# A change to a kernel

A Trainium2 kernel in raw Bass. Each change is traced through the code before it is run; then its result is given, and at the end why.

## The inputs

From the reference program:

~~~python
D_MODEL = 1024
BATCH = 1
SEQ = 256
DEPTH = 2
D_POOL = D_MODEL // 2
POOL_WINDOWS = (2, 4, 8, 16)
N_POOL_GROUPS = len(POOL_WINDOWS)
POOL_GROUP = D_POOL // N_POOL_GROUPS
D_ATTN = D_MODEL // 2
HEAD_DIM = 64
N_HEADS = D_ATTN // HEAD_DIM
DILATED_PATTERNS = ((128, 1), (512, 4), (2048, 16))
Q_BLOCK = 128
D_IN = D_POOL + 3 * D_ATTN
D_FF = 2816
N_EXPERTS = 8
TOP_K = 2
D_FF_EXPERT = 3584
EPS = 1e-6
N_DENSE = (DEPTH + 1) // 2
N_MOE = DEPTH // 2
D_MIX = D_MODEL
N_HEADS_A = 4
N_HEADS_B = 4
N_HEADS_C = D_MIX // HEAD_DIM - N_HEADS_A - N_HEADS_B
ROPE_DIM = HEAD_DIM // 4
ROPE_THETA = 500000.0
MOBA_BLOCK = 256
MOBA_TOPK = 3
DSA_TOPK = 256
IDX_HEADS = 8
IDX_DIM = 64
N_MOD = 9
RMS_EPS = 1e-6
NEG = -1e30
D_IN_2 = sum(SPLIT_SIZES)
_drawn_inputs = setup_inputs
def setup_inputs(seed=0):
    out = dict(first_inputs(seed))
    for name, value in second_inputs(seed + 1).items():
        if name != "x":
            out[name + "_2"] = value
    return out
def setup_inputs(seed=0):
    import zlib
    import numpy as np
    out = dict(_drawn_inputs(seed))
    spreads = {}
    factors = {'b_ada_2': 2.671, 'norm_g_2': 2.771, 'qk_g_2': 8.0, 'out_g_2': 4.263}
    for name, (base, spread) in spreads.items():
        noise = np.random.default_rng([zlib.crc32(name.encode()), seed]).standard_normal(out[name].shape)
        drawn = base * np.exp(spread * noise) if base else spread * noise
        out[name] = __import__('jax').numpy.asarray(drawn.astype(out[name].dtype))
    for name, factor in factors.items():
        out[name] = (out[name] * factor).astype(out[name].dtype)
    return out
~~~

## The kernel

This version passes the check below. Parts that the changes do not touch are left out, as marked.

~~~python
from contextlib import ExitStack
import concourse.bass as bass
import numpy as np
from concourse import mybir
P = 128
T = 256
D = 1024
KB = D // P
TT = T // P
D_FF = 2816
D_FFX = 3584
NE = 8
IDX = 8
NS = 4
TILE = 3072
FB = TILE // KB // P
COLS = FB * P
HD = 64
# ... lines 19 to 28 left out
IN1_F, IN1_V = 4, (256, 256)
# ... lines 30 to 35 left out
QKV_DST = (4, 5, 8, 9, None, None, None, None, 6, 7, 10, 11)
F_ORDER = (8, 9, 10, 11, 12, 0, 1, 2, 3, 4, 5, 6, 7, 13, 17, 14, 18, 15, 19, 16, 20)
# ... lines 38 to 41 left out
FX = D_FFX // P
# ... lines 43 to 50 left out
FFN_STAGE = (2, 5, 6, 9, 10, 13)
MOE_STAGE = 5
HEADS = {0: 0, 1: 2, 2: 3, 5: 6, 6: 7, 7: 9, 8: 10, 9: 11, 10: 13}
HEAD_AT = {n: i for i, n in enumerate(HEADS)}
# ... lines 55 to 61 stand in the diff
SPLIT_INPUTS = ["n0", "c0", "n1", "n2", "c1", "n5", "n6", "c2", "n7", "n8", "n9", "c3", "n10"]
Y_STAGE = (1, 2, 4, 5, 6, 8, 9, 10, 12, 13)
CONST = {}
_at = 0
for _n, _w in (("ident", P), ("headmean", P), ("rot", P), ("after", P),
# ... lines 67 to 80 left out
def build(nc, x_in, wstream, astream, crow, wpool, wrouter, vectors, consts, out):
# ... lines 82 to 87 left out
    with ctx:
        def sb(name, shape, dtype=fp32):
            return ctx.enter_context(nc.sbuf_tensor(name, shape, dtype))
        def sem(name):
            return ctx.enter_context(nc.semaphore(name))
# ... lines 93 to 95 left out
        xT = sb("xT", [P, KB, T])
        hT = sb("hT", [P, KB, T])
        cat = hT
        a_parts = sb("a_parts", [P, 2, KB, T], fp32r)
        a_hi, a_lo = a_parts[:, 0], a_parts[:, 1]
        sq = sb("sq", [P, KB, T])
        proj = sb("proj", [P, 21, T])
# ... lines 103 to 105 left out
        vtok = sb("vtok", [P, TT, 1032])
# ... lines 107 to 110 left out
        st_l = two_heads(proj[:, 8:11, :].rearrange("p k t -> p (k t)"), 0), two_heads(spare, 0)
        sm2 = (sm, sq[:, 4:8, :])
        pT = sb("pT", [P, 4, TT, P])
        small = sb("small", [P, 64])
        rope_t = branch[:, 0:4 * T].rearrange("p (i b t) -> p i b t", i=2, b=2)
        o_sq = sq[:, 0:2, :], proj[:, 6:8, :]
# ... lines 117 to 122 stand in the diff
                st_d[:, 0, 1])
        st_a = two_heads(sm[:, :, :].rearrange("p k t -> p (k t)"), 0), two_heads(spare, 3 * T)
        norm_s = pT[:, 0:2, :, :].rearrange("p a k t -> p a (k t)")
        sg, hid = sm[:, 0:2, :], sm[:, 2:4, :]
        hid_hi = sb("hid_hi", [P, 2, T], fp32r)
        hid_lo = sb("hid_lo", [P, 2, T], fp32r)
        ytok = proj[:, 0:2 * NE, :].rearrange("p (t j k) c -> p t j (k c)", t=TT, j=2)
        diag, gate = proj[:, 2 * NE, :], proj[:, 2 * NE + 1, :]
# ... lines 131 to 157 left out
        ones = sb("ones", [P, P])
# ... lines 159 to 162 left out
        def C(name):
            a, w = CONST[name]
            return cst[:, a:a + w]
        def V(name, i=0, n=None):
            a, w = VEC[name]
            return vec[:, a + i:a + i + (n or 1)]
        ps = ctx.enter_context(nc.psum_tensor("ps", [P, 8, 512], fp32))
        Y = ps[:, 0:4, :].rearrange("p b (h t) -> p (b h) t", h=2)
        SS = ps[:, 6, :]
# ... lines 172 to 176 left out
        hi_ready = sem("hi_ready")
        split_ready = sem("split_ready")
        split_used = sem("split_used")
        ah_ready = sem("ah_ready")
        as_ready = sem("as_ready")
# ... lines 182 to 189 left out
        x_ready = sem("x_ready")
# ... lines 191 to 201 left out
        head_hi = sem("head_hi")
        head_lo = sem("head_lo")
        y_done = sem("y_done")
        norm_root = sem("norm_root")
        normed = sem("normed")
        h_ready = sem("h_ready")
# ... lines 208 to 212 left out
        in_ready = sem("in_ready")
        in_copied = sem("in_copied")
# ... lines 215 to 222 left out
        pt_ready = sem("pt_ready")
        pt_copied = sem("pt_copied")
# ... lines 225 to 287 left out
        qsq_ready = sem("qsq_ready")
        qss_ready = sem("qss_ready")
# ... lines 290 to 295 stand in the diff
        rope_ready = sem("rope_ready")
        il_ready = sem("il_ready")
# ... lines 298 to 325 left out
        UP = 2 * KB * P
# ... lines 327 to 332 left out
        UNITS_BEFORE = [0]
# ... lines 334 to 340 left out
        for tiles in IN_TILES:
            units = []
            for i, (kind, j) in enumerate(tiles):
                n = FB if kind == "f" else TT
                units += [(i, kind, FB * j + b if kind == "f" else (j, b), b == n - 1) for b in range(n)]
            UNITS.append(units)
        def unit_bank(m, n):
            if m < 2:
                return n if n < 4 else 4 + n % 2
            return n % 4 if m < 2 or n < 19 else n % 2
        def bank_free(m, n):
            if n >= (4 if m < 2 else 19):
                return UNITS_BEFORE[m] + n - 1
            return max(UNITS_BEFORE[m] + n - 3, 1)
        def tile_half(stage, i, h):
            w = 2 * D if stage in IN_STAGE[:2] and i >= IN1_F else TILE
            return h * w // 2, (h + 1) * w // 2
# ... lines 358 to 370 left out
        def wait_unit(engine, m, u):
            i, last = unit_tile(m, u)
            if last:
                engine.wait_ge(split_used, i + 1)
            else:
                engine.wait_ge(in_ready, not_last[m, u])
# ... lines 377 to 388 left out
        def index_bank(i):
            return 4 + i % 4
# ... lines 391 to 402 stand in the diff
        done = 0
        for stage in Y_STAGE:
            if stage == MOE_STAGE:
                continue
            for k in range(KB):
                last = k == KB - 1 or (stage not in FFN_STAGE and k % FB == FB - 1)
# ... lines 409 to 413 left out
        def _(sp):
# ... lines 415 to 425 left out
            def load(i, up, down):
                s = i % NS
                if up:
                    sp.dma_start(ring[:, s, 0:UP], tile(i, 0, UP)).then_inc(tile_in[s], 16)
                if down:
                    sp.dma_start(ring[:, s, UP:TILE], tile(i, UP, TILE)).then_inc(down_in[s], 16)
            def up_free(i):
# ... lines 433 to 435 left out
                elif stage in FFN_STAGE:
                    sp.wait_ge(split_ready, 2 * SPLITS[stage] + up_part(i - STARTS[stage]) + 1)
# ... lines 438 to 440 left out
            sp.dma_start(xT[:, :, :], x_in).then_inc(x_loaded, 16)
            for i in range(2):
                load(i, True, True)
            for dst, src in ((cst[:, :], consts), (wp[:, :, :], wpool), (wr[:, :, :], wrouter)):
                sp.dma_start(dst, src).then_inc(consts_loaded, 16)
# ... lines 446 to 457 left out
            for a, b in ((0, 6), (6, KB)):
                sp.wait_ge(x_ready, KB * 10 + b)
                sp.dma_start(out[:, a:b, :], xT[:, a:b, :]).then_inc(stored, 16)
            sp.wait_ge(stored, 32)
        @block.gpsimd
        def _(pool):
            nc.gpsimd.memset(ones[:, :], 1.0).then_inc(const_set, 1)
            nc.gpsimd.memset(win[0][:, :, 0:16], 0.0).then_inc(const_set, 1)
            nc.gpsimd.memset(win[1][:, :, 0:16], 0.0).then_inc(const_set, 1)
            nc.gpsimd.memset(upad[:, :, 0:16], 0.0).then_inc(const_set, 1)
# ... lines 468 to 470 left out
            def norm(n):
                if n == 5:
                    pool.sem_inc(pair_ready, 3)
                for i in range(0 if n == 5 else 3):
                    pool.wait_ge(sq_ready, KB * norm_at(n) + 2 * i + 2)
                    nc.gpsimd.tensor_tensor(sq[:, 2 * i, :], sq[:, 2 * i, :], sq[:, 2 * i + 1, :], ALU.add)\
                        .then_inc(pair_ready, 1)
# ... lines 478 to 490 left out
            def windows(m):
# ... lines 492 to 495 left out
                for i, step in enumerate((1, 2, 4, 8)):
                    dst = win[i % 2]
# ... lines 498 to 542 left out
            pool.wait_ge(as_ready, KB * (SPLIT_INPUTS.index("c0") + 1))
# ... lines 544 to 554 left out
            pool.wait_ge(x_ready, KB * 4)
# ... lines 556 to 564 left out
            pool.wait_ge(as_ready, KB * (SPLIT_INPUTS.index("c2") + 1))
# ... lines 566 to 576 left out
        def _(act):
# ... lines 578 to 580 left out
            def head(n, half, unused=True):
                stage, at = HEADS[n], head_part(n, half)
                q = SPLITS[stage]
                act.wait_ge(tile_in[STARTS[stage] % NS], 16 * (STARTS[stage] // NS + 1))
                if at.stop > UP:
                    act.wait_ge(down_in[STARTS[stage] % NS], 16 * (STARTS[stage] // NS + 1))
                if q >= 2 and unused:
                    act.wait_ge(split_used, q - 1)
                nc.scalar.activation(w_hi[:, q % 2, at], ring[:, STARTS[stage] % NS, at], ACT.Copy)\
                    .then_inc(head_hi, 1)
            def inverse_root(dst, log, squares, eps, scale=1.0):
                after(act, "act", nc.scalar.activation(log, squares, ACT.Ln, scale=scale, bias=eps))
# ... lines 593 to 598 stand in the diff
                    head(n, 0)
                    head(n, 1)
                if n == 5:
                    act.wait_ge(both_roots, 1)
# ... lines 603 to 608 stand in the diff
                if early and HEADS[n] not in FFN_STAGE:
# ... lines 610 to 617 stand in the diff
                if n == 3:
                    act.wait_ge(both_squares, 1)
# ... lines 620 to 631 stand in the diff
                        if k == 0:
                            act.wait_ge(mod_done, MOD_BATCH[n])
                        shift = mod[:, (n - 5) // 3, 3 * ((n - 5) % 3) * KB + k:
                                    3 * ((n - 5) % 3) * KB + k + 1]
                        nc.scalar.activation(a_hi[:, k, :], sq[:, k, :], ACT.Identity, bias=shift)\
                            .then_inc(ah_ready, 1)
                        if n == 5:
                            nc.scalar.activation(hT[:, k, :], xT[:, k, :], ACT.Square).then_inc(final_sq, 1)
                if n in HEADS:
# ... lines 641 to 647 stand in the diff
                r, q = (STARTS[stage] + 1) % NS, (SPLITS[stage] + 1) % 2
                act.wait_ge(split_used, SPLITS[stage])
                act.wait_ge(tile_in[r], 16 * ((STARTS[stage] + 1) // NS + 1))
                return nc.scalar.activation(w_hi[:, q, at], ring[:, r, at], ACT.Copy)
            def split_input(name, src, ready, before):
                for k in range(KB):
                    act.wait_ge(ready, before + k + 1)
                    nc.scalar.activation(a_hi[:, k, :], src[:, k, :], ACT.Copy).then_inc(ah_ready, 1)
            def hi(stage, i, a, b):
# ... lines 657 to 660 left out
                nc.scalar.activation(w_hi[:, q % 2, a:b], ring[:, (STARTS[stage] + i) % NS, a:b], ACT.Copy)\
                    .then_inc(hi_ready, 1)
            def hi_tile(stage, i):
                if i < STREAM[stage]:
                    for h in range(2):
                        hi_half(stage, i, h)
            def hi_half(stage, i, h):
# ... lines 668 to 670 left out
                hi(stage, i, *tile_half(stage, i, h))
            def hi_outproj(stage):
                for i in range(2, OUTP):
                    hi_tile(stage, i)
            def in_copies(m, first=0, end=None):
# ... lines 676 to 695 stand in the diff
            def key_squares(m):
                act.wait_ge(in_copied, UNITS_BEFORE[m] + 15)
                nc.scalar.activation(hT[:, :, :], proj[:, 0:8, :], ACT.Square)\
                    .then_inc(qsq_ready, 1)
            def key_root(m):
                for g in range(2):
                    dst = hT[:, 4 * g:4 * g + 4, :]
                    act.wait_ge(qss_ready, 2 * (m - 2) + g + 1)
                    inverse_root(dst, dst, ps[:, 4 + 2 * g:6 + 2 * g, :].rearrange("p b (h t) -> p (b h) t", h=2),
                                 V("eps")).then_inc(root_ready, 1)
# ... lines 706 to 729 left out
            def copy_turned(u):
                act.wait_ge(pt_ready, u + 1)
                if u >= 8:
                    tt = u % 2
                    act.wait_ge(o_ready, u)
                    dst = pT[:, :, 0:tt + 1, :]
                    src = ps[:, 6:8, :].rearrange("p b (h k t) -> p (b h) k t", h=2, k=TT)[:, :, 0:tt + 1, :]
                elif u % 2 == 0:
                    dst = pT[:, :, u % 4 // 2, :]
                    src = ps[:, 2:4, :].rearrange("p b (h k t) -> p (b h) k t", h=2, k=TT)[:, :, 0, :]
                else:
                    dst = proj[:, 0:4, :].rearrange("p (a b) t -> p a b t", a=2) if u % 4 == 1 else \
                        proj[:, 4:12, :].rearrange("p (a b) t -> p a b t", a=2)[:, :, 0:2, :]
                    src = ps[:, 2:4, :].rearrange("p a (b t) -> p a b t", b=2)
                nc.scalar.activation(dst, src, ACT.Copy).then_inc(pt_copied, 1)
# ... lines 745 to 748 left out
            def pooled(m):
                for j in range(2):
                    act.wait_ge(z_ready, 2 * m + j + 1)
                    nc.scalar.activation(cat[:, 2 * j:2 * j + 2, :],
                                         ps[:, 6 + j, :].rearrange("p (b t) -> p b t", b=2),
                                         ACT.Copy).then_inc(z_copied, 1)
                act.wait_ge(z_copied, 2 * (m + 1))
                nc.scalar.activation(sq[:, 0:4, :], cat[:, 0:4, :], ACT.Square).then_inc(csq_ready, 1)
            def first_root(m):
                act.wait_ge(css_ready, 2 * m + 1)
                inverse_root(proj[:, 14, :], proj[:, 14, :], SS[:, 0:T], V("eps"), 1.0 / 512).then_inc(cat_root, 1)
            def second_root(m):
                act.wait_ge(css_ready, 2 * m + 2)
                inverse_root(proj[:, 15, :], proj[:, 15, :], ps[:, 7, 0:T], V("eps"), 1.0 / 512).then_inc(cat_root, 1)
            def o_root(m, j):
                dst = o_root_of(j)
# ... lines 765 to 767 left out
            def cat_hi(m, part):
                for k in part:
                    act.wait_ge(cat_ready, KB * m + k + 1)
                    nc.scalar.activation(a_hi[:, k, :], cat[:, k, :], ACT.Copy).then_inc(ah_ready, 1)
# ... lines 772 to 775 left out
            def mixer1(m):
# ... lines 777 to 779 left out
                in_copies(m, 0, 5)
                exps(u)
# ... lines 782 to 787 stand in the diff
                in_copies(m, 10, 13)
                pooled(m)
# ... lines 790 to 818 left out
            def stick_exp(m, pair):
# ... lines 820 to 823 left out
                nc.scalar.activation(st_a[pair % 2], st_z[pair], ACT.Exp, scale=-1.0).then_inc(a_exp, 1)
            def copy_sticks(m, pair):
                act.wait_ge(co_ready, 4 * (m - 2) + pair + 1)
                nc.scalar.activation(sq[:, 4 + pair, :], weigh_bank(pair), ACT.Square).then_inc(co_squares, 1)
                nc.scalar.activation(cat[:, 4 + pair, :], weigh_bank(pair), ACT.Copy).then_inc(co_copied, 1)
# ... lines 829 to 955 left out
            def moe_fast():
                def expert(n_e, r, last=False):
                    for c in range(FX):
# ... lines 959 to 970 left out
                        nc.scalar.activation(hid_hi[:, n % 2, 0:w], ps[:, 6, 0:w], ACT.Copy).then_inc(xhid_hi, 1)
# ... lines 972 to 1000 left out
                        if n_e == 0 and c == TURN + 1:
                            act.wait_ge(gp_ready, 1)
                            nc.scalar.activation(scatter[0:CAP, :], ps[0:CAP, 7, 0:T], ACT.Copy).then_inc(gp_copied, 1)
# ... lines 1004 to 1009 left out
                nc.scalar.activation(ye[0:CAP, 0:512], ps[0:CAP, 2 * ((NE - 1) % 2), :], ACT.Copy).then_inc(ye_ready, 1)
# ... lines 1011 to 1027 left out
            for i in range(4):
                act.wait_ge(ht_ready, i + 1)
                nc.scalar.activation(htok[:, i // 2, (i % 2) * 512:(i % 2 + 1) * 512], ps[:, 4 + i % 2, :],
                                     ACT.Copy).then_inc(ht_copied, 1)
# ... lines 1032 to 1035 left out
            for l in range(2):
# ... lines 1037 to 1040 left out
                norm(7 + 3 * l)
                ffn(3 + 2 * l, FF)
        @block.vector
        def _(dve):
            dve.wait_ge(x_loaded, 16 * 2)
            dve.wait_ge(const_set, 4)
# ... lines 1047 to 1053 stand in the diff
                if n >= 5:
                    s_at = lambda k: 3 * ((n - 5) % 3) * KB + k
                    e = SPLIT_INPUTS.index(f"n{n}")
                elif n < 3:
                    e = SPLIT_INPUTS.index(f"n{n}")
# ... lines 1059 to 1065 stand in the diff
                    dve.wait_ge(second_hi, SECOND_AT[n] + 1)
# ... lines 1067 to 1075 stand in the diff
                        nc.vector.scalar_tensor_tensor(hT[:, k, :], xT[:, k, :], g, norm_s[:, 1, :],
                                                       ALU.mult, ALU.mult).then_inc(h_ready, 1)
                    else:
                        by = both[:, 2 * KB + k:2 * KB + k + 1] if n == 5 else gs[:, n - 5, k:k + 1]
                        nc.vector.scalar_tensor_tensor(sq[:, k, :], xT[:, k, :], by, norm_s[:, 1, :],
                                                       ALU.mult, ALU.mult).then_inc(normed, 1)
                def rest(k):
                    dve.wait_ge(ah_ready, KB * e + k + 1)
                    if n >= 5:
                        dve.wait_ge(normed, KB * (n - 5) + k + 1)
                        at = s_at(k)
                        nc.vector.scalar_tensor_tensor(
# ... lines 1088 to 1097 stand in the diff
                    scaled(0)
# ... lines 1099 to 1110 stand in the diff
                    else:
# ... lines 1112 to 1117 stand in the diff
                nc.vector.tensor_tensor(w_lo[:, q, a:b], ring[:, (STARTS[stage] + i) % NS, a:b],
                                        w_hi[:, q, a:b], ALU.subtract).then_inc(split_ready, 1)
                if free:
                    dve.wait_ge(split_ready, n + 1)
                    dve.sem_inc(tile_used, 1)
            def lo_tiles(stage, tiles):
# ... lines 1124 to 1131 stand in the diff
                    last, count = Y_COUNT[Y_STAGE[r], k | 1]
                    dve.wait_ge(split_used if last else y_done, count)
                    if gate is None:
                        ins = nc.vector.tensor_tensor(xT[:, k, :], xT[:, k, :], Y[:, k, :], ALU.add)
                    else:
                        ins = nc.vector.scalar_tensor_tensor(xT[:, k, :], Y[:, k, :],
# ... lines 1138 to 1143 stand in the diff
                s_ps = ps[:, bank:bank + 2, :].rearrange("p b (h t) -> p (b h) t", h=2)[:, :, 0:nk]
                dve.wait_ge(s_ready, u + 1)
                if u >= 2:
# ... lines 1147 to 1170 left out
            def cat_rest(m, p):
                k = p
                dve.wait_ge(ah_ready, KB * SPLIT_INPUTS.index(f"c{m}") + p + 1)
                dve.wait_ge(cat_ready, KB * m + p + 1)
                nc.vector.tensor_tensor(a_lo[:, k, :], cat[:, k, :], a_hi[:, k, :],
                                        ALU.subtract).then_inc(as_ready, 1)
            def cat_norm(m):
# ... lines 1178 to 1185 left out
                lo_tiles(IN_STAGE[m] + 1, range(2, OUTP))
            def lo_outproj(m, j, h):
                stage = IN_STAGE[m] + 1
                lo(stage, j, h * TILE // 2, (h + 1) * TILE // 2, 2 * (SPLITS[stage] + j) + h, h == 1)
            def mixer1(m):
# ... lines 1191 to 1204 stand in the diff
                lo_outproj(m, 0, 0)
                dve.wait_ge(cat_root, 2 * m + 1)
                for p in range(first):
# ... lines 1208 to 1215 left out
            def mixer2(m):
                l = m - 2
                tiles = STREAM[IN_STAGE[m]]
                def qk_scaled(blocks):
                    for b in blocks:
                        dve.wait_ge(root_ready, 2 * l + b // 4 + 1)
                        nc.vector.scalar_tensor_tensor(proj[:, b, :], proj[:, b, :],
                                                       qkg[:, 4 * l + b // 2:4 * l + b // 2 + 1],
                                                       hT[:, b, :], ALU.mult, ALU.mult).then_inc(qk_ready, 1)
# ... lines 1225 to 1260 left out
                def barred(pair):
# ... lines 1262 to 1267 left out
                    nc.vector.tensor_tensor(st_z[pair], stick_banks(pair),
                                            C("barred").unsqueeze(1).broadcast_to([P, 2, T + P]),
                                            ALU.subtract).then_inc(zm_ready, 1)
# ... lines 1271 to 1278 left out
                def beta(pair):
                    n = 4 * l + pair
                    dve.wait_ge(sp_ready, n + 1)
                    nc.vector.tensor_tensor(st_z[pair], st_kept[pair], st_z[pair], ALU.subtract).then_inc(beta_ready, 1)
# ... lines 1283 to 1671 left out
            def modulation(g):
# ... lines 1673 to 1676 left out
                for n in ((0,), (1, 2), (3,), (4, 5))[g]:
                    l, j = divmod(n, 3)
                    scale = mod[:, l, (3 * j + 1) * KB:(3 * j + 2) * KB]
# ... lines 1680 to 1683 left out
                if g == 0:
                    for i in range(0, 8):
                        nc.vector.tensor_scalar(qkg[:, i:i + 1], V("qk_g", i),
                                                HD ** -0.5 if i % 2 == 0 else 1.0, None, ALU.mult)\
                            .then_inc(mod_step, 1)
                dve.wait_ge(mod_step, 8 + 2 * (1, 3, 4, 6)[g])
                dve.sem_inc(mod_done, 1)
            norm(0)
            mixer1(0)
# ... lines 1693 to 1699 stand in the diff
            residual(2)
            norm(3)
            router()
            moe()
            for l in range(2):
                norm(5 + 3 * l)
                ffn(2 + 2 * l, FF)
                if l == 0:
                    dve.wait_ge(x_ready, KB * 5)
# ... lines 1709 to 1716 left out
        def _(pe):
            mm = nc.tensor.matmul
# ... lines 1719 to 1722 left out
            def mm3(o, stationary, moving, start, stop):
                mm(o, stationary[0], moving[0], start=start, stop=False, skip_group_check=True)
                mm(o, stationary[0], moving[1], start=False, stop=False, skip_group_check=True)
                return mm(o, stationary[1], moving[0], start=False, stop=stop, skip_group_check=True)
            def parts(stage, i, a, b):
                q = (SPLITS[stage] + i) % 2
                return w_hi[:, q, a:b], w_lo[:, q, a:b]
            def wait_half(stage, i, k):
                if k % (KB // 2) == 0:
                    pe.wait_ge(split_ready, 2 * (SPLITS[stage] + i) + k // (KB // 2) + 1)
            def wait_input(name, k):
                pe.wait_ge(as_ready, KB * SPLIT_INPUTS.index(name) + k + 1)
            def norm(n):
                blocks = range(KB) if n == 5 else (0, 2, 6, 4, 7)
                for k in blocks:
                    if k < 6 and n != 5:
                        pe.wait_ge(pair_ready, 3 * norm_at(n) + k // 2 + 1)
                    else:
# ... lines 1741 to 1749 stand in the diff
                    ins = mm(ps[:, FINAL_BANK, 0:T], ones[:, :], hT[:, 2 * i, :], start=i == 0, stop=i == KB // 2 - 1)
                ins.then_inc(final_ss, 1)
# ... lines 1752 to 1767 stand in the diff
                        ins = mm3(ps[:, b, 0:T], parts(stage, 0, at, at + P),
                                  (a_hi[:, k, :], a_lo[:, k, :]), k == 0, k == KB - 1)
                        if k == KB - 1:
                            ins.then_inc(split_used if b == FB - 1 else in_ready, 1)
                for n, (i, kind, at, last) in enumerate(UNITS[m // 2]):
                    if i:
                        bank = unit_bank(m, n)
                        pe.wait_ge(in_copied, bank_free(m, n))
                        b = (at - FB * (at // FB)) if kind == "f" else at[1]
# ... lines 1777 to 1794 left out
            def between_units1(m, n):
                u = 4 * m
                if n == 4:
# ... lines 1798 to 1803 stand in the diff
                    turned(u, 0)
                if n == 9:
                    pe.wait_ge(pt_copied, u + 1)
                    turned(u + 1, 1)
                if n == 12:
# ... lines 1809 to 1814 left out
                    pe.wait_ge(in_copied, UNITS_BEFORE[m] + 12)
# ... lines 1816 to 1823 left out
            def between_units(m, n):
# ... lines 1825 to 1833 left out
                for j in ROPE_JOBS.get(n, ()):
# ... lines 1835 to 1840 left out
                    else:
                        pe.wait_ge(in_copied, before + b - 8 + w)
# ... lines 1843 to 1846 left out
                for i in INDEX_JOBS.get(n, ()):
# ... lines 1848 to 1854 left out
                    mm(ps[:, index_bank(i), 0:P * (tt + 1)], proj[r:r + HD, 8 + j // 2, tt * P:(tt + 1) * P],
                       proj[r:r + HD, 12, 0:P * (tt + 1)], start=True, stop=True).then_inc(il_ready, 1)
# ... lines 1857 to 1866 left out
                if n == 23:
                    pe.wait_ge(in_copied, before + 19)
# ... lines 1869 to 1936 left out
            def scores(u, tt, qb, kb):
                nk, bank = P * (tt + 1), 0 if u < 8 else 4
# ... lines 1939 to 1954 left out
            def values(u, tt, v0):
# ... lines 1956 to 1960 left out
                bank = 4 + u % 2 if u < 8 else 3
# ... lines 1962 to 2061 left out
            def ffn(f, n, norm_n):
                base, stage = chunks_before(f), FFN_STAGE[f]
                q0 = SPLITS[stage]
                def up(c, r=0):
# ... lines 2066 to 2069 left out
                    for k, g in [(k, g) for k in range(KB) for g in range(2)] if c < 2 else \
# ... lines 2071 to 2078 left out
                        hi, lo = parts(stage, c, at, at + P)
                        bank = gu_bank(c) + g
# ... lines 2081 to 2188 left out
            def moe_fast():
# ... lines 2190 to 2192 left out
                    nc.tensor.transpose(ps[:, 6, 0:CAP], hid[0:CAP, n % 2, 0:P], C("ident")[0:CAP, 0:CAP]).then_inc(xturn_ready, 1)
# ... lines 2194 to 2212 left out
                def down(n, r):
                    b, c, bank = n % 2, n % FX, 2 * (n // FX % 2)
# ... lines 2215 to 2244 left out
                def expert(n_e, r, last=False):
                    for c in range(FX):
# ... lines 2247 to 2254 left out
                        for half in range(2):
                            if last and c == TURN_BACK[half]:
                                pe.wait_ge(mixed_ready, TT)
# ... lines 2258 to 2269 left out
                        if n_e == 0 and c == TURN:
                            pe.wait_ge(gplace_ready, TT)
# ... lines 2272 to 2276 left out
                pe.sem_inc(xdown_done, 2)
                pe.sem_inc(xturn_ready, 2)
# ... lines 2279 to 2286 left out
            def moe():
                pe.wait_ge(place_ready, TT)
                gather(0, 6)
                pe.wait_ge(wide_ready, 1)
                gather(1, 7)
                is_wide = nc.tensor.value_load(wide[0:1, 0:1], min_val=0, max_val=1)
                with nc.tensor.If(is_wide == 0):
# ... lines 2294 to 2304 stand in the diff
            moe()
            for l in range(2):
                norm(5 + 3 * l)
                ffn(2 + 2 * l, FF, 5 + 3 * l)
                norm(6 + 3 * l)
# ... lines 2310 to 2327 left out
def _constants():
    c = np.zeros((P, N_CONST), np.float32)
    def put(name, a):
        at, w = CONST[name]
# ... lines 2332 to 2343 left out
    for tt in range(TT):
# ... lines 2345 to 2356 left out
    cos, sin = np.ones((P, T), np.float32), np.zeros((P, T), np.float32)
# ... lines 2358 to 2373 left out
    at = 0
# ... lines 2375 to 2427 left out
~~~

## The check

Each version is built for the chip and then run in the instruction-level simulator with its race detector on. The run must end, and the outputs must be finite and agree with the reference within bounds. A version can fail by a data race, a semaphore race, a deadlock, NaN or inf, wrong values, a read of memory that it has not written, or a refusal by the build. The simulator fills memory that was never written with NaN and refuses most reads of bytes that still belong to an earlier tile.

## Change 1, to the kernel above

~~~diff
--- before.py
+++ after.py
@@ -55,7 +55,7 @@
 SECOND_AT = {n: i for i, n in enumerate(n for n in HEADS if HEADS[n] in FFN_STAGE)}
 CAT_FIRST = 4
 FINAL_AT = 8
-WARM = 24
+WARM = 30
 FINAL_BANK = 3
 NORM_AFTER = {0: 2, 2: 6, 3: 8, 4: 9}
 SPLITS = [STARTS[i] - (STREAM[MOE_STAGE] if i > MOE_STAGE else 0) for i in range(len(STREAM) + 1)]
@@ -117,6 +117,7 @@
         relu_l = branch[:, 4 * T:12 * T].rearrange("p (b t) -> p b t", b=8)
         select = (sb("select0", [P, P]), sq[:, 3, :])
         top8 = sb("top8", [P, 8])
+        root_of = sb("root_of", [P, TT])
         st_d = branch[:, 0:4 * 2 * (T + P)].rearrange("p (b i h t) -> p b i h t", b=2, i=2, h=2)
         st_kept = st_d[:, 0, 0], st_d[:, 1, 0], st_d[:, 0, 0], st_d[:, 1, 0]
         st_z = (st_d[:, 0, 1], st_d[:, 1, 1], two_heads(pT[:, :, :, :].rearrange("p a t c -> p (a t c)"), 0),
@@ -290,6 +291,8 @@
         qk_ready = sem("qk_ready")
         rot_ready = sem("rot_ready")
         root_ready = sem("root_ready")
+        token_roots = sem("token_roots")
+        by_token = sem("by_token")
         o_sums = sem("o_sums")
         o_rooted = sem("o_rooted")
         cos_ready = sem("cos_ready")
@@ -391,12 +394,20 @@
         def head_part(n, half):
             if HEADS[n] in FFN_STAGE:
                 return slice(half * D, (half + 1) * D)
-            cut = UP if n else TILE // 2
-            return slice(half * cut, cut + half * (TILE - cut))
+            if n == 0:
+                return slice(half * D, (half + 1) * D)
+            return slice(half * UP, UP + half * (TILE - UP))
+        def heads_before(n):
+            return 2 * HEAD_AT[n] + (n > 0)
+        RAW = (0, 2)
+        def h_before(n):
+            return KB * (n // 2)
         def norm_at(n):
             return n - (n > 4)
         def head_half(n, k):
-            if HEADS[n] not in FFN_STAGE and n:
+            if n == 0:
+                return {0: 0, D // COLS: 1, UP // COLS: 2}.get(k)
+            if HEADS[n] not in FFN_STAGE:
                 return {0: 0, UP // COLS: 1}.get(k)
             return {0: 0, KB // 2: 1}.get(k)
         Y_COUNT = {}
@@ -593,6 +604,8 @@
                 return nc.scalar.activation(dst, log, ACT.Exp, scale=-0.5)
             def norm(n):
                 early = n in NORM_AFTER.values()
+                def opened():
+                    act.sem_inc(hi_ready, 1 if HEADS[n] in FFN_STAGE else 2)
                 if n in (2, 5, 6, 8, 9):
                     nc.scalar.preload_act_table_set("natural_log_exp_and_others")
                 if n in HEADS and n and not early:
@@ -603,6 +616,11 @@
                 for k in range(KB):
                     if n:
                         act.wait_ge(x_ready, KB * (n - 1 - (n == 5)) + k + 1)
+                    if n in RAW:
+                        nc.scalar.activation(a_hi[:, k, :], xT[:, k, :], ACT.Identity,
+                                             scale=V("norm_mix", (n // 2) * KB + k)).then_inc(ah_ready, 1)
+                        if n == 0 and k in (1, 3, 5):
+                            head(0, k // 2)
                     nc.scalar.activation(sq[:, k, :], xT[:, k, :], ACT.Square,
                                          scale=both[:, KB + k:KB + k + 1] if n == 5 else D ** -0.5)\
                         .then_inc(sq_ready, 1)
@@ -610,8 +628,9 @@
                     head(n, 1)
                 if n in SECOND_AT:
                     second(n, 0).then_inc(second_hi, 1)
-                if n == 0:
-                    head(n, 0)
+                if n in RAW:
+                    opened()
+                    hi_tile(HEADS[n], 1)
                 act.wait_ge(ss_ready, norm_at(n) + 1)
                 inverse_root(norm_s[:, 1, :], norm_s[:, 0, :], SS[:, 0:T],
                              both[:, 3 * KB:3 * KB + 1] if n == 5 else V("eps")).then_inc(norm_root, 1)
@@ -620,12 +639,10 @@
                     after(act, "act", nc.scalar.activation(both[:, KB:2 * KB], both[:, 0:KB], ACT.Ln))
                     nc.scalar.activation(both[:, KB:2 * KB], both[:, KB:2 * KB], ACT.Exp, scale=0.5)\
                         .then_inc(both_roots, 1)
-                if n in HEADS:
-                    if n == 0:
-                        head(n, 1)
-                    act.sem_inc(hi_ready, 1 if HEADS[n] in FFN_STAGE else 2)
-                if n < 3:
-                    split_input(f"n{n}", hT, h_ready, KB * n)
+                if n in HEADS and n not in RAW:
+                    opened()
+                if n == 1:
+                    split_input("n1", hT, h_ready, h_before(1))
                 elif n >= 5:
                     for k in range(KB):
                         act.wait_ge(normed, KB * (n - 5) + k + 1)
@@ -641,7 +658,7 @@
                     stage = HEADS[n]
                     if stage in FFN_STAGE:
                         second(n, 1).then_inc(hi_ready, 1)
-                    else:
+                    elif n not in RAW:
                         hi_tile(stage, 1)
             def second(n, half):
                 stage, at = HEADS[n], slice(half * D, (half + 1) * D)
@@ -676,20 +693,23 @@
                 stage = IN_STAGE[m]
                 for n, (i, kind, at, last) in list(enumerate(UNITS[m // 2]))[first:end]:
                     bank = unit_bank(m, n)
-                    wait_unit(act, m, n)
+                    if m >= 2 or kind == "v":
+                        wait_unit(act, m, n)
                     if kind == "v":
                         cols, (v, tt) = IN_COLS[m // 2], at
                         a, b = sum(cols[:v]), sum(cols[:v + 1])
-                        nc.scalar.activation(vtok[:, tt, a:b], ps[:, bank, 0:b - a], ACT.Copy)\
+                        if m < 2:
+                            act.wait_ge(in_copied, UNITS_BEFORE[m] + IN1_F * FB)
+                            act.wait_ge(by_token, m + 1)
+                            nc.scalar.activation(vtok[:, tt, a:b], ps[:, bank, 0:b - a], ACT.Identity,
+                                                 scale=root_of[:, tt:tt + 1]).then_inc(in_copied, 1)
+                        else:
+                            nc.scalar.activation(vtok[:, tt, a:b], ps[:, bank, 0:b - a], ACT.Copy)\
+                                .then_inc(in_copied, 1)
+                    elif m >= 2:
+                        nc.scalar.activation(proj[:, F_ORDER[at], :], ps[:, bank, 0:T], ACT.Copy,
+                                             scale=HD ** -0.5 if 13 <= F_ORDER[at] < 17 else 1.0)\
                             .then_inc(in_copied, 1)
-                    else:
-                        if m < 2 and 4 <= at < 8:
-                            dst, scale = upad[:, at - 4, 16:16 + T], 1.0
-                        else:
-                            isq = at in (0, 1, 8, 9) if m < 2 else (13 <= F_ORDER[at] < 17)
-                            dst = proj[:, QKV_DST[at] if m < 2 else F_ORDER[at], :]
-                            scale = HD ** -0.5 if isq else 1.0
-                        nc.scalar.activation(dst, ps[:, bank, 0:T], ACT.Copy, scale=scale).then_inc(in_copied, 1)
                     if last:
                         if i + 2 < STREAM[stage]:
                             hi_tile(stage, i + 2)
@@ -782,6 +802,8 @@
                 in_copies(m, 5, 6)
                 exps(u + 1)
                 in_copies(m, 6, 8)
+                act.wait_ge(token_roots, m + 1)
+                nc.scalar.activation(root_of[:, :], ps[:, 7, 0:TT], ACT.Copy).then_inc(by_token, 1)
                 copy_turned(u)
                 in_copies(m, 8, 10)
                 copy_turned(u + 1)
@@ -1047,7 +1069,7 @@
             def head(n, half):
                 at = head_part(n, half)
                 r, q = STARTS[HEADS[n]] % NS, SPLITS[HEADS[n]] % 2
-                dve.wait_ge(head_hi, 2 * HEAD_AT[n] + half + 1)
+                dve.wait_ge(head_hi, heads_before(n) + half + 1)
                 nc.vector.tensor_tensor(w_lo[:, q, at], ring[:, r, at], w_hi[:, q, at], ALU.subtract)\
                     .then_inc(head_lo, 1)
             def norm(n):
@@ -1059,7 +1081,7 @@
                 if n == 5:
                     head(n, 0)
                     head(n, 1)
-                if n in (2, 6, 9):
+                if n in (6, 9):
                     head(n, 1)
                 if n in SECOND_AT:
                     stage = HEADS[n]
@@ -1067,9 +1089,8 @@
                     q = (SPLITS[stage] + 1) % 2
                     nc.vector.tensor_tensor(w_lo[:, q, 0:D], ring[:, (STARTS[stage] + 1) % NS, 0:D],
                                             w_hi[:, q, 0:D], ALU.subtract).then_inc(second_lo, 1)
-                if n == 0:
-                    head(0, 0)
-                dve.wait_ge(norm_root, norm_at(n) + 1)
+                if n not in RAW:
+                    dve.wait_ge(norm_root, norm_at(n) + 1)
                 def scaled(k):
                     if n < 4:
                         g = V("norm_ffn" if n % 2 else "norm_mix", (n // 2) * KB + k)
@@ -1088,10 +1109,17 @@
                             a_lo[:, k, :], sq[:, k, :], mod[:, (n - 5) // 3, at:at + 1], a_hi[:, k, :],
                             ALU.add, ALU.subtract).then_inc(as_ready, 1)
                     else:
-                        dve.wait_ge(h_ready, KB * n + k + 1)
+                        dve.wait_ge(h_ready, h_before(n) + k + 1)
                         nc.vector.tensor_tensor(a_lo[:, k, :], hT[:, k, :], a_hi[:, k, :],
                                                 ALU.subtract).then_inc(as_ready, 1)
-                if n == 3:
+                if n == 0:
+                    for k in range(KB):
+                        raw_rest(n, k)
+                        if k in (1, 3, 5):
+                            head(0, k // 2)
+                elif n == 2:
+                    head(2, 1)
+                elif n == 3:
                     for k in range(KB):
                         scaled(k)
                 else:
@@ -1099,12 +1127,10 @@
                     for k in range(1, KB):
                         scaled(k)
                         rest(k - 1)
-                        if n == 0 and k == 4:
-                            head(0, 1)
                     rest(KB - 1)
                 if n in HEADS:
                     stage = HEADS[n]
-                    dve.wait_ge(head_lo, 2 * HEAD_AT[n] + 2)
+                    dve.wait_ge(head_lo, heads_before(n) + (3 if n == 0 else 2))
                     if stage in FFN_STAGE:
                         dve.sem_inc(split_ready, 1)
                         lo(stage, 1, D, UP, 2 * SPLITS[stage] + 1, False)
@@ -1112,6 +1138,12 @@
                         dve.sem_inc(split_ready, 2)
                         dve.sem_inc(tile_used, 1)
                         lo_tiles(stage, [1])
+            def raw_rest(n, k):
+                dve.wait_ge(ah_ready, KB * SPLIT_INPUTS.index(f"n{n}") + k + 1)
+                if n:
+                    dve.wait_ge(x_ready, KB * (n - 1) + k + 1)
+                nc.vector.scalar_tensor_tensor(a_lo[:, k, :], xT[:, k, :], V("norm_mix", (n // 2) * KB + k),
+                                               a_hi[:, k, :], ALU.mult, ALU.subtract).then_inc(as_ready, 1)
             def lo(stage, i, a, b, n, free):
                 dve.wait_ge(hi_ready, n + 1)
                 q = (SPLITS[stage] + i) % 2
@@ -1124,8 +1156,10 @@
                 for i in tiles:
                     for h in range(2):
                         lo(stage, i, *tile_half(stage, i, h), 2 * (SPLITS[stage] + i) + h, h == 1)
-            def residual(r, gate=None, early=None):
+            def residual(r, gate=None, early=None, raw=None):
                 for k in range(KB):
+                    if raw and k >= 2:
+                        raw_rest(raw, k - 2)
                     if early and k == 6:
                         head(early, 0)
                         head(early, 1)
@@ -1138,6 +1172,8 @@
                                                              hg[:, gate, k:k + 1], xT[:, k, :],
                                                              ALU.mult, ALU.add)
                     ins.then_inc(x_ready, 1)
+                for k in (KB - 2, KB - 1) if raw else ():
+                    raw_rest(raw, k)
             def masked(u, mask):
                 nk, buf, at = P * (u % 2 + 1), sm2[u % 2], 16 * (u % 2)
                 bank = 0 if u < 8 else 4
@@ -1191,14 +1227,40 @@
                 u, stage = 4 * m, IN_STAGE[m]
                 first = CAT_FIRST
                 masks = [C(f"lmult{i}") for i in range(2)]
-                lo_tiles(stage, [2])
+                def lo_part(i, h):
+                    lo(stage, i, *tile_half(stage, i, h), 2 * (SPLITS[stage] + i) + h, h == 1)
+                def scaled_unit(n):
+                    wait_unit(dve, m, n)
+                    if 4 <= n < 8:
+                        dst, scale = upad[:, n - 4, 16:16 + T], 1.0
+                    else:
+                        dst, scale = proj[:, QKV_DST[n], :], HD ** -0.5 if n in (0, 1, 8, 9) else 1.0
+                    nc.vector.scalar_tensor_tensor(dst, ps[:, unit_bank(m, n), 0:T], scale, norm_s[:, 1, :],
+                                                   ALU.mult, ALU.mult).then_inc(in_copied, 1)
+                dve.wait_ge(norm_root, norm_at(2 * m) + 1)
+                for n in range(3):
+                    scaled_unit(n)
+                lo_part(2, 0)
+                scaled_unit(3)
+                lo_part(2, 1)
+                scaled_unit(4)
                 dve.wait_ge(consts_loaded, 16 * 3)
                 masked(u, masks[0])
+                scaled_unit(5)
                 divided(u)
                 masked(u + 1, masks[1])
-                lo_tiles(stage, [3])
+                scaled_unit(6)
+                lo_part(3, 0)
+                scaled_unit(7)
+                lo_part(3, 1)
                 divided(u + 1)
-                lo_tiles(stage, [4, 5])
+                scaled_unit(8)
+                lo_part(4, 0)
+                scaled_unit(9)
+                lo_part(4, 1)
+                scaled_unit(10)
+                scaled_unit(11)
+                lo_tiles(stage, [5])
                 masked(u + 2, masks[0])
                 divided(u + 2)
                 masked(u + 3, masks[1])
@@ -1693,7 +1755,7 @@
             residual(0, early=1)
             norm(1)
             ffn(0, FF)
-            residual(1)
+            residual(1, raw=2)
             norm(2)
             both_norms()
             mixer1(1)
@@ -1741,9 +1803,9 @@
                         pe.wait_ge(sq_ready, KB * norm_at(n) + k + 1)
                     ins = mm(SS[:, 0:T], ones[:, :], sq[:, k, :], start=k == 0, stop=k == KB - 1)
                 ins.then_inc(ss_ready, 1)
-                if n in HEADS:
+                if n in HEADS and n not in RAW:
                     for _ in range(6):
-                        mm(ps[:, 7, 0:T], ones[:, :], xT[:, 0, :] if n == 0 else C("cos"), start=True, stop=True)
+                        mm(ps[:, 7, 0:T], ones[:, :], C("cos"), start=True, stop=True)
             def final_sum():
                 for i in range(KB // 2):
                     pe.wait_ge(final_pairs, i + 1)
@@ -1752,16 +1814,18 @@
             def wait_head(n, k):
                 half = head_half(n, k)
                 if half is not None:
-                    pe.wait_ge(head_lo, 2 * HEAD_AT[n] + half + 1)
+                    pe.wait_ge(head_lo, heads_before(n) + half + 1)
                 wait_input(f"n{n}", k)
             def wait_h(n, k):
-                pe.wait_ge(h_ready, KB * n + k + 1)
+                pe.wait_ge(h_ready, h_before(n) + k + 1)
             def inproj(m, n):
                 u = UNITS_BEFORE[m]
                 stage = IN_STAGE[m]
                 if u:
                     pe.wait_ge(in_copied, u)
                 for k in range(KB):
+                    if n in RAW and k == KB - 1:
+                        norm(n)
                     wait_head(n, k)
                     for b in range(FB):
                         at = k * COLS + b * P
@@ -1798,6 +1862,11 @@
                     pe.wait_ge(consts_loaded, 16 * 3)
                     pe.wait_ge(in_copied, UNITS_BEFORE[m] + 4)
                     scores(u, 0, 4, 8)
+                    pe.wait_ge(norm_root, norm_at(2 * m) + 1)
+                    for tt in range(TT):
+                        ins = mm(ps[:, 7, tt:tt + 1], norm_s[:, 1, tt * P:(tt + 1) * P], C("ident")[:, 0:1],
+                                 start=True, stop=True)
+                    ins.then_inc(token_roots, 1)
                 if n == 5:
                     scores(u + 1, 1, 4, 8)
                 if n == 7:
@@ -2294,11 +2363,9 @@
                     moe_fast()
                 with nc.tensor.Else():
                     moe_wide()
-            norm(0)
             mixer1(0, 0)
             norm(1)
             ffn(0, FF, 1)
-            norm(2)
             mixer1(1, 2)
             norm(3)
             router()
~~~

### Trace

**Step 1. The diff in order.**
- WARM goes from 24 to 30. A new SBUF tensor `root_of [P, TT]` and semaphores `token_roots`, `by_token` appear.
- `head_part`, `heads_before`, `h_before`, `head_half` and `RAW = (0, 2)`: head 0 now has three parts.
- Act `norm`: for n 0 and 2, `a_hi` is x times gain. `opened()` and `hi_tile(.., 1)` move before the `ss_ready` wait.
- Act `in_copies`: for m < 2 the f units are no longer copied. v units are scaled by `root_of`.
- Act `mixer1`: copy of `ps[:, 7, 0:TT]` to `root_of`, just before `copy_turned(u)`.
- DVE `norm`, `raw_rest`, `residual(raw=)`: `a_lo` from x. `norm_root` is no longer awaited there for RAW.
- DVE `mixer1`: `scaled_unit(0..11)` reads PSUM and `norm_s[:, 1, :]`, writes `proj`/`upad` and increments `in_copied`.
- PE: `norm(n)` moves inside `inproj` at k = 7. Two one-column matmuls go into bank 7 at n == 4.

**Step 2. Head 0 parts.** The slices are 0:1024, 1024:2048 and 2048:3072. COLS is 384. The k = 2 block is 768:1152 and needs part 1, and `D // COLS` = 2. The k = 5 block is 1920:2304 and needs part 2, and `UP // COLS` = 5. Only the third part has `at.stop > UP`, so it alone waits for `down_in`. Act and DVE both issue parts at k = 1, 3, 5. The DVE final wait is 3, and head 1 starts from `heads_before(1)` = 3. The counts agree.

**Step 3. Can norm 0 deadlock?** PE blocks k = 0..6 need `as_ready` and `head_lo`, which come from `raw_rest(0, k)` and `head`. Both depend only on act work before its `ss_ready` wait. At k = 7 PE runs `norm(0)`, whose `sq_ready` and `pair_ready` also come from that work. `ss_ready` then releases act. DVE `lo_tiles(stage, [1])` needs `hi_ready`, given by `opened()` (2) and by `hi_tile` before the same wait. No cycle is seen in the printed lines. SS is bank 6 while units 0..2 accumulate in banks 0..2, so no `first_mm` flag clears another group.

**Step 4. `h_ready` counts.** Norm 0 no longer increments it. Norm 1 starts from `h_before(1)` = 0, norm 3 from 8. Norms 1 and 3 make eight increments each, which fits.

**Step 5. Is the algebra sound?** Scaling f outputs along the free dimension by the token root is exact apart from rounding. For v units the token is the partition. The matmul of `norm_s[:, 1, tt*P:(tt+1)*P]` with column 0 of ident gives out[p] = norm_s[0, tt*P + p], the root for that token. `start=True` twice in bank 7 clears bits, not the first column's data, as the Trainium skill's PSUM page states. DVE takes one PSUM tensor and one SBUF tensor, which is legal.

**Step 6. `in_copied` from two engines.** DVE gives increments 1..12. Act waits for `UNITS_BEFORE[m] + IN1_F * FB`, which is +12, before its first v copy. FB is 3 and IN1_F is 4, so the two sources do not mix. The act copy of bank 7 waits for `token_roots`, and `by_token` orders `root_of` before its use as a scale.

**Step 7. Who else owns the bytes of `norm_s`?** It was short lived before: read in norm while hT was made. Now `scaled_unit` reads it up to unit 11. The unchanged line is `norm_s = pT[:, 0:2, :, :].rearrange("p a k t -> p a (k t)")`. Hence `norm_s[:, 1, 0:128]` is `pT[:, 1, 0, :]`.

`copy_turned(u)` for u = 0 takes the branch `u % 2 == 0` with `dst = pT[:, :, u % 4 // 2, :]`, which is `pT[:, :, 0, :]` over all four entries of the second dimension. That includes `pT[:, 1, 0, :]`, the roots of tokens 0..127. For m = 1, u is 4 and the index is again 0.

**Step 8. When does that write happen against the reads?** Act runs `in_copies(m, 6, 8)`, which for f units now waits for nothing and copies nothing (units 6 and 7 are not last in their tile). Then come `token_roots`, the root copy and `copy_turned(u)`, which waits only for `pt_ready >= u + 1`. That is raised by PE `turned(u, 0)` at n == 7.

DVE order is: `divided(u)`, `masked(u + 1)`, `scaled_unit(6)`, `lo_part(3, 0)`, `scaled_unit(7)`, `lo_part(3, 1)`, `divided(u + 1)`, `scaled_unit(8)`, then 9, 10, 11. The transpose of u needs `divided(u)`, which precedes `scaled_unit(6)` in program order. Bank reuse asks `in_copied` for unit 7 as `bank_free` = 7 - 1 = 6, so only units up to 5 are surely finished. The body of `turned` is left out. It could cover at most the reads that can finish before PE proceeds.

**Step 9. Could a hidden wait in `turned` save it?** For unit 8, PE must produce it after `turned(u, 0)` at n == 7, or at best in the adjacent slot. `scaled_unit(8)` waits for that unit. Nothing in act's path from `pt_ready` to the write of pT waits for `in_copied`. So the write of `pT[:, :, 0, :]` and the read of `norm_s[:, 1, :]` in `scaled_unit(8)` are unordered in both directions: a data race.

For the last trips it is worse. At n == 9 PE does `pe.wait_ge(pt_copied, u + 1)` before continuing. Units 10 and 11 are multiplied after that wait at the latest placement. Their `scaled_unit` reads therefore find transposed probabilities where roots of tokens 0..127 should be. Making the race safe by waiting for unit 11 would close a cycle with this PE wait, so an unseen ordering of that sort cannot be present in a running kernel.

**Step 10. The root transpose itself.** The two PE matmuls reading `norm_s` at n == 4 precede `turned(u, 0)` on PE, and act waits for `token_roots` before writing pT. That reader is protected. The DVE readers are not.

**Step 11. Remaining places.** `raw_rest(2, k)` in `residual` runs after the increment for block k, with its `x_ready` and `ah_ready` waits. The a buffers were last read by up projections, which precede the down products that `x_ready` depends on. Bank 7 is reused by z products after PE's n == 9 wait on `pt_copied`, which is later in act's queue than the root copy. The loading wait for `vec` on act is in lines left out.

**Step 12. Weighing.** Step 7 to 9 gives an overlap between act's write of pT and DVE's later reads of `norm_s`, in both mixers. Unordered reads around units 8 and 9 should trip the race detector. Corrupted scales for units 10 and 11 would give wrong values as well. The race is expected to be reported first, with wrong values second.

Verdict before the run: it fails with a data race (chance of passing: 4 in 100).

### Result

The version failed with a data race.

~~~text
RaceCondition: Single-core race (core 0)
WRITE(pT) without proper synchronization with prior op READ(pT) which is DVE instruction #30, but this WRITE is only synchronized with DVE instructions through #27.
Prior Instruction I-9343 : DVE TensorScalarPtr wait:S[in_ready]>=6 out=[dt.float32@branch_set+832:[[3264, 128], [1, 256]]] in=[dt.float32@ps_set+2560:[[4096, 128], [1, 256]], 1, dt.float32@pT_set+256:[[1024, 128], [1, 256]]] op0=AluOpType.mult reverse0=False op1=AluOpType.mult reverse1=False apply_transpose=False is_tensor_scalar_addr=False is_scalar_tensor_tensor=True is_tensor_tensor_scan=False negate_second_output=False  update:S[in_copied]++1
Current Instruction I-3767 : ACT Activation wait:S[pt_ready]>=1 out=[dt.float32@pT_set:[[1024, 128], [256, 4], [1, 128]]] in=[dt.float32@ps_set+1024:[[4096, 128], [256, 4], [1, 128]], 0, 1, 0] func=ActivationFunctionType.Copy  update:S[pt_copied]++1
~~~

## Trying a fix

Steps 7 to 9 found this. ACT I-3767 is `copy_turned(0)`; DVE I-9343 reads roots at `pT_set+256` for unit 7: `ps_set+2560` is bank 5, `branch_set+832` is `upad[:, 3]`. Roots need bytes untouched until unit 11: `pT[:, 2:4, 1, :]`, rewritten only by `copy_turned(u + 2)`.

~~~diff
--- before.py
+++ after.py
@@ -125,4 +125,5 @@
         st_a = two_heads(sm[:, :, :].rearrange("p k t -> p (k t)"), 0), two_heads(spare, 3 * T)
         norm_s = pT[:, 0:2, :, :].rearrange("p a k t -> p a (k t)")
+        root_halves = pT[:, 2:4, 1, :]
         sg, hid = sm[:, 0:2, :], sm[:, 2:4, :]
         hid_hi = sb("hid_hi", [P, 2, T], fp32r)
@@ -633,5 +634,6 @@
                     hi_tile(HEADS[n], 1)
                 act.wait_ge(ss_ready, norm_at(n) + 1)
-                inverse_root(norm_s[:, 1, :], norm_s[:, 0, :], SS[:, 0:T],
+                inverse_root(root_halves if n in RAW else pT[:, 1, :, :], pT[:, 0, :, :],
+                             SS[:, 0:T].rearrange("p (k t) -> p k t", k=TT),
                              both[:, 3 * KB:3 * KB + 1] if n == 5 else V("eps")).then_inc(norm_root, 1)
                 if n == 3:
@@ -1236,5 +1238,7 @@
                     else:
                         dst, scale = proj[:, QKV_DST[n], :], HD ** -0.5 if n in (0, 1, 8, 9) else 1.0
-                    nc.vector.scalar_tensor_tensor(dst, ps[:, unit_bank(m, n), 0:T], scale, norm_s[:, 1, :],
+                    nc.vector.scalar_tensor_tensor(dst.rearrange("p (k t) -> p k t", k=TT),
+                                                   ps[:, unit_bank(m, n), 0:T].rearrange("p (k t) -> p k t", k=TT),
+                                                   scale, root_halves,
                                                    ALU.mult, ALU.mult).then_inc(in_copied, 1)
                 dve.wait_ge(norm_root, norm_at(2 * m) + 1)
@@ -1865,5 +1869,5 @@
                     pe.wait_ge(norm_root, norm_at(2 * m) + 1)
                     for tt in range(TT):
-                        ins = mm(ps[:, 7, tt:tt + 1], norm_s[:, 1, tt * P:(tt + 1) * P], C("ident")[:, 0:1],
+                        ins = mm(ps[:, 7, tt:tt + 1], root_halves[:, tt, :], C("ident")[:, 0:1],
                                  start=True, stop=True)
                     ins.then_inc(token_roots, 1)
~~~

`copy_turned(u)` writes only index 0 of the third dimension, the new roots sit at index 1. The next printed-order write follows the unit 12 copy, whose wait covers all twelve `in_copied` increments, and the `token_roots` wait covers PE. No space or count changes. The risks are a left-out user of that half of `pT`, the split access patterns, and a second fault in the new ordering that this race hid. A pass is more likely than not. Chance of passing: 66 in 100.

The patched version failed with a data race.

~~~text
PsumBankConflict: PSUM bank conflict (core 0): PE WRITE(ps) and the earlier DVE READ(ps) both use PSUM bank 1, partitions 0-31, and nothing orders them: the earlier instruction is DVE instruction #281 and engine PE is only synchronized with DVE instructions through #280. Two engines may not access one 2048-byte PSUM bank within the same 32-partition quadrant at the same time, reads included and whether or not their bytes overlap (here partitions 0-127 on DVE and 0-127 on PE): the bank is one single-ported RAM per partition and the hardware does not arbitrate. On trn2 the NEFF runs to completion and NRT reports TRAINIUM_NC_ERROR_TYPE_PSUM_COLLISION (NRT_EXEC_COMPLETED_WITH_ERR, code 1004), a colliding read can return corrupted data and a colliding Activation or DVE write is mostly dropped; measured for every pairing of a PE write, an Activation read or write and a DVE read or write in one block, clean across quadrants and across banks. Order the two with a semaphore wait, or put them on different banks. (neuron-cc's scheduler fences such pairs, in a pass concourse does not run; Tile s
~~~

### A second try, on top of the first

The `pT` race is gone; a fault that it hid now shows. The message, cut after "Tile s", has PE write bank 1 while DVE #281 reads it, with PE synchronized through #280. Likely #281 is the block 2 addition of `residual(1, raw=2)`: `Y[:, 2, :]` is in bank 1. `raw_rest(2, 0)` stands directly before it, and its `as_ready` is the last thing `inproj(1, 2)` waits for at k = 0 before writing banks 0, 1 and 2. Formerly `norm(2)` ran before `inproj`, and its squares waited for all of `x_ready`; moving it to k = 7 lost that order. PE needs the additions of blocks 0 to 5, `x_ready` at KB + 6, before its first product. Blocks 2 and 3 alone would leave bank 2 exposed. Bank 3 is first written after k = 7.

~~~diff
--- before.py
+++ after.py
@@ -1829,4 +1829,6 @@
                     pe.wait_ge(in_copied, u)
                 for k in range(KB):
+                    if n == 2 and k == 0:
+                        pe.wait_ge(x_ready, KB + 6)
                     if n in RAW and k == KB - 1:
                         norm(n)
~~~

Two residuals give eight `x_ready` increments each, so KB + 6 is reached after block 5 of the second, the last reader of banks 0 to 2. Bank 3 stays covered by the sums of `norm(2)`. No cycle is seen: those additions need earlier PE products, and their `raw_rest` calls need only act copies that wait for `x_ready`. The count assumes that no left-out line raises `x_ready`. Another hidden ordering fault in the second mixer remains the main risk. Chance of passing: 75 in 100.

The patched version passed the check.

The pass confirms both orders together. The first patch was run without the wait, but the wait was not run without the first patch, and the patched version was not run on a chip. The wait cures the second fault and gives up the overlap of the first products with the additions of blocks 2 to 5. "rewritten only by `copy_turned(u + 2)`" is false: from u = 8 on, `copy_turned` with `tt` = 1 also writes index 1 of the third dimension, and `st_z[2]` also lies on `pT`; both writes belong to `mixer2`. The place of `copy_turned(u + 2)` after unit 12 was a guess at left-out lines.

## Why change 1 failed

Two rules decide the case. By the Trainium skill's architecture page, engines run independently, and unsynchronised access to the same memory is a real hazard. Before the change, the root row was used up in DVE's `scaled` before the first projection unit could finish, since block 7 of every unit needs the last `rest`. A chip would be harmed: roots of tokens 0 to 127 can be replaced by turned probabilities.

By the Trainium skill's PSUM page, two engines may not access one bank and quadrant at once, reads included. Here the bytes overlap as well: a first product of `inproj(1, 2)` overwrites `Y` blocks that `residual(1, raw=2)` may not have added yet. A wait for `as_ready` covers only the additions issued before that `raw_rest`. The sums of `norm(2)` gave the missing order while they stood in front of `inproj`.

The trace in hindsight. The forecast was right, and by the true cause. Step 7 decided it by laying `pT[:, :, 0, :]` over the root row; step 8 listed the orderings that fall short.

Step 9 looked at unit 8 and step 12 at "units 8 and 9", while the reported reader is unit 7; step 8's bound, "only units up to 5 are surely finished", already left it open. The result settles the doubt about the left-out body of `turned`: it does not order unit 7.

The second fault was not foreseen. Step 3 tested the move of `norm(n)` into `inproj` for deadlock and for accumulation flags, and step 11 followed the a buffers; neither asked whether banks 0 to 2 still held `Y` for the residual.

The wrong values for units 10 and 11 were not run. The patched version lacks that overlap, since `scaled_unit` reads `root_halves`. Step 11's remarks on the a buffers and on the z products in bank 7 rested on left-out lines.

To carry over. When a change makes a scratch value live longer, resolve its name to the underlying tensor and check every writer of those elements until the new last read. Check also which waits left the writer's queue with the moved work, and, when a call moves later, what its waits had ordered for the instructions that now run before it.
